# A change to a kernel

A Trainium2 kernel in raw Bass. Each change is traced through the code before it is run; then its result is given, and at the end why.

## The inputs

From the reference program:

~~~python
D_MODEL = 1024
BATCH = 1
SEQ = 512
DEPTH = 1
MIX_WIDTH = D_MODEL
CONV_WIDTH = MIX_WIDTH // 2
CONV_GROUPS = 8
CONV_K = 3
HGRN_WIDTH = MIX_WIDTH - CONV_WIDTH
HGRN_HEAD_DIM = 128
HGRN_HEADS = HGRN_WIDTH // HGRN_HEAD_DIM
CHUNK = 64
IN_COLS = 3 * CONV_WIDTH + 4 * HGRN_WIDTH
N_MEM = 256
MEM_HEADS = 4
MEM_HEAD_DIM = D_MODEL // MEM_HEADS
PEER_HEADS = 8
PEER_N_KEYS = 128
PEER_N_EXPERTS = PEER_N_KEYS * PEER_N_KEYS
PEER_DK = 128
PEER_TOPK = 16
PEER_BLOCK = 128
EPS = 1e-6
kernel_name = "hymba_conv_hgrn2_memxattn_peer"
_drawn_inputs = setup_inputs
def setup_inputs(seed: int = 0) -> dict:
    key = jax.random.key(seed)
    ks = jax.random.split(key, 24)
    f32 = jnp.float32
    L, D = DEPTH, D_MODEL
    def nrm(k, shape, scale):
        return jax.random.normal(k, shape, f32) * scale
    def gain(k, shape):
        return 1.0 + 0.02 * jax.random.normal(k, shape, f32)
    return {
        "x": jax.random.normal(ks[0], (BATCH, SEQ, D), f32),
        "mem": jax.random.normal(ks[1], (BATCH, N_MEM, D), f32),
        "mix_norm_w": gain(ks[2], (L, D)),
        "w_in": nrm(ks[3], (L, D, IN_COLS), D ** -0.5),
        "conv_w": nrm(ks[4], (L, CONV_K, CONV_WIDTH), CONV_K ** -0.5),
        "conv_norm_w": gain(ks[5], (L, CONV_WIDTH)),
        "hgrn_lb_logits": 0.1 * jax.random.normal(ks[6], (L + 1, HGRN_WIDTH), f32),
        "hgrn_norm_w": gain(ks[7], (L, HGRN_WIDTH)),
        "w_out": nrm(ks[8], (L, MIX_WIDTH, D), MIX_WIDTH ** -0.5),
        "xattn_norm_w": gain(ks[9], (L, D)),
        "mem_norm_w": gain(ks[10], (L, D)),
        "wq_mem": nrm(ks[11], (L, D, D), D ** -0.5),
        "wkv_mem": nrm(ks[12], (L, D, 2 * D), D ** -0.5),
        "wo_mem": nrm(ks[13], (L, D, D), D ** -0.5),
        "ffn_norm_w": gain(ks[14], (L, D)),
        "peer_w_query": nrm(ks[15], (L, D, PEER_HEADS * 2 * PEER_DK), D ** -0.5),
        "peer_sub_keys": nrm(ks[16], (L, PEER_HEADS, 2, PEER_N_KEYS, PEER_DK), PEER_DK ** -0.5),
        "peer_down": nrm(ks[17], (L, PEER_N_EXPERTS, D), D ** -0.5),
        "peer_up": nrm(ks[18], (L, PEER_N_EXPERTS, D), 0.5),
        "final_norm_w": gain(ks[19], (D,)),
    }
def setup_inputs(seed=0):
    import zlib
    import numpy as np
    out = dict(_drawn_inputs(seed))
    spreads = {}
    factors = {'hgrn_lb_logits': 4.178,
     'hgrn_norm_w': 3.102,
     'xattn_norm_w': 6.272,
     'mem_norm_w': 5.1,
     'final_norm_w': 8.062,
     'ffn_norm_w': 7.712}
    for name, (base, spread) in spreads.items():
        noise = np.random.default_rng([zlib.crc32(name.encode()), seed]).standard_normal(out[name].shape)
        drawn = base * np.exp(spread * noise) if base else spread * noise
        out[name] = __import__('jax').numpy.asarray(drawn.astype(out[name].dtype))
    for name, factor in factors.items():
        out[name] = (out[name] * factor).astype(out[name].dtype)
    return out
~~~

## The kernel

This version passes the check below. Parts that the changes do not touch are left out, as marked.

~~~python
from contextlib import ExitStack
import concourse.bass as bass
from concourse import mybir
F32 = mybir.dt.float32
F32R = mybir.dt.float32r
U32 = mybir.dt.uint32
ALU = mybir.AluOpType
ACT = mybir.ActivationFunctionType
AX_X = mybir.AxisListType.X
P = 128
D = 1024
KC = D // P
SEQ = 512
NT = SEQ // P
NM = 256
MT = NM // P
CW = 512
CC = CW // P
HH = 4
CH = 64
NCH = SEQ // CH
MH = 4
DH = D // MH
PH = 8
NK = 128
# ... lines 26 to 29 left out
FRONT = 84
AHEAD = 8
EARLY = AHEAD * 4 + 8
GT = 2
GROUPS = NK // GT
FIRST_D = EARLY // GT - 1
TB = 8
V_MIX, V_CONV, V_HGRN, V_LB0, V_LB1, V_ATT, V_MEM, V_FFN, V_CW = 0, 8, 12, 16, 20, 24, 32, 40, 48
NV = V_CW + 3 * CC
def build(nc, x_in, mem_in, vecs_in, final_in, front_w, keys_in, down_in, up_in, out, gate_dram, hid_dram):
    ctx = ExitStack()
    with ctx:
        def sem(name):
            return ctx.enter_context(nc.semaphore(name))
        KB = 256
        with ExitStack() as over:
# ... lines 46 to 50 left out
            hT_half = halves("hT", 60, [KC, SEQ], 60)
            up_half = halves("up", 140, [4, D], 92)
            wgt_half = halves("wgt", 172, [4, SEQ], 172)
            memT_half = halves("memT", 188, [KC, NM], 188)
        kept = ctx.enter_context(nc.sbuf_tensor("kept", [P, 44 * KB], F32))
        ctx.enter_context(nc.sbuf_tensor("under_w", [P, 16 * KB], F32))
        arena = ctx.enter_context(nc.sbuf_tensor("arena", [P, 146 * KB], F32))
        psum = ctx.enter_context(nc.psum_tensor("psum", [P, 8, 512], F32))
        def at(kb, n, *dims):
            where, kb = (kept, kb) if kb < 44 else (arena, kb - 60)
            a = where[:, int(kb * KB):int(kb * KB) + n]
            if len(dims) == 2:
                return a.rearrange("p (a b) -> p a b", a=dims[0])
            if len(dims) == 3:
                return a.rearrange("p (a b c) -> p a b c", a=dims[0], b=dims[1])
            return a
        x = at(0, NT * D, NT, D)
        vec = at(16, NV)
        ident = at(16.5, P)
        ones = at(17, P)
        iota = at(17.5, P)
        causal = at(18, P)
        fin_w = at(18.5, D)
        ss = at(22.5, 16)
        ms = at(22.5625, 16)
        rt = at(22.625, 16)
        rs = at(22.6875, 16)
# ... lines 78 to 97 stand in the diff
        S = at(92, HH * NCH * P, HH, NCH, P)
        sq = at(188, HH * SEQ, HH, SEQ)
        rinv = at(196, HH * SEQ, HH, SEQ)
        reset = at(204, SEQ)
        qT = at(108, KC * SEQ, KC, SEQ)
        prob = at(124, 2 * NT * NM, 2, NT, NM)
        pT = at(132, 2 * MT * SEQ, 2, MT, SEQ)
        qpT = at(108, 16 * SEQ, 16, SEQ)
        score = at(140, NT * 16 * NK, NT, 16 * NK)
# ... lines 107 to 118 left out
        esum = at(131.5, 16)
        hkT = at(132, 3 * SEQ, 3, SEQ)
        hid = [at(138, SEQ), at(204, SEQ)]
        hot = at(92, 2 * 2 * TB * P, 2, 2, TB * P)
# ... lines 123 to 129 stand in the diff
        block_used = sem("block_used")
        high_ready = sem("high_ready")
        low_ready = sem("low_ready")
        up_high, up_low = sem("up_high"), sem("up_low")
        consts = sem("consts")
# ... lines 135 to 142 stand in the diff
        ffnn = Norm("ffn", x, hn, hT_half, NT, V_FFN)
        bank_free = sem("bank_free")
        i_out, k_out, v_out = sem("i_out"), sem("k_out"), sem("v_out")
        i_done, v_done = sem("i_done"), sem("v_done")
        lb_diff, lb_exp = sem("lb_diff"), sem("lb_exp")
        exp_fqg, fg_ready, logf_ready, G_ready, expG_ready, qk_ready = (
            sem(n) for n in ("exp_fqg", "fg_ready", "logf_ready", "G_ready", "expG_ready", "qk_ready"))
        conv_sq, conv_sum, conv_root = (sem(n) for n in ("conv_sq", "conv_sum", "conv_root"))
        ke_tr, ke_out, a_done, a_ready = (sem(n) for n in ("ke_tr", "ke_out", "a_done", "a_ready"))
        u_done, u_used, s_ready, o_done, o_sq, o_sum, o_root = (
            sem(n) for n in ("u_done", "u_used", "s_ready", "o_done", "o_sq", "o_sum", "o_root"))
        mix_done, x_mixed = sem("mix_done"), sem("x_mixed")
        q_out, sc_done, sc_max, sc_exp, p_ready, p_tr, pT_out, ao_done, ao_out = (
            sem(n) for n in ("q_out", "sc_done", "sc_max", "sc_exp", "p_ready", "p_tr", "pT_out", "ao_done", "ao_out"))
        att_done, x_att = sem("att_done"), sem("x_att")
# ... lines 158 to 164 stand in the diff
        ld_hid = [sem(f"ld_hid{s}") for s in range(4)]
# ... lines 166 to 172 stand in the diff
        class Steps:
            def __init__(self, eng, own):
                self.eng, self.own, self.n = eng, own, 0
            def put(self, ins):
                ins.then_inc(self.own, 1)
                self.n += 1
            def end(self):
                self.eng.wait_ge(self.own, self.n)
# ... lines 181 to 185 left out
        def _(sp):
# ... lines 187 to 192 left out
            with sp.Fori(1, FRONT // RING) as r:
                for s in range(RING):
                    sp.wait_ge(low_ready, r * RING + (s + 1 - RING))
                    load_block(r * RING + s, s)
            with sp.Fori(0, EARLY // RING + 1) as r:
                for s in range(RING):
                    sp.wait_ge(low_ready, r * RING + (FRONT + s + 1 - RING))
                    load_down(r * RING + s, s)
# ... lines 201 to 208 stand in the diff
            for s in range(4):
                load_up(s, s)
            for s in range(2):
# ... lines 212 to 239 stand in the diff
            sp.wait_ge(out_stored, 16 * NT)
        @block.gpsimd
        def _(pool):
            step = Steps(pool, pool_step)
            nc.gpsimd.memset(ones, 1.0).then_inc(consts, 1)
            step(nc.gpsimd.memset(ident, 0.0))
# ... lines 246 to 250 left out
            nc.gpsimd.affine_select(out=causal[:, CH:P], in_=causal[:, CH:P], compare_op=ALU.is_ge, fill=0.0,
                                    base=-CH, pattern=[[0, P - CH]], channel_multiplier=1).then_inc(consts, 1)
# ... lines 253 to 255 left out
            nc.gpsimd.memset(reset.rearrange("p (c t) -> p c t", t=CH)[:, :, 0:1], 0.0).then_inc(consts, 1)
            def low(b, s):
                pool.wait_ge(high_ready, b + 1)
                nc.gpsimd.tensor_tensor(w_half[1][:, s % 2, :], ring[:, s, :], w_half[0][:, s % 2, :].bitcast(F32),
                                        ALU.subtract).then_inc(low_ready, 1)
            def low_up(i, s):
# ... lines 262 to 272 stand in the diff
            def both(i0, slot):
                for k in range(2):
                    low(i0 + (FRONT + 2 + k), (FRONT + slot + 2 + k) % 4)
                for k in range(2):
# ... lines 277 to 284 left out
        def _(act):
            act.dma_start(x, x_in.rearrange("(t p) d -> p t d", p=P)).then_inc(ld_x, 16)
            act.dma_start(vec, vecs_in).then_inc(ld_vec, 16)
            act.dma_start(mem, mem_in.rearrange("(t p) d -> p t d", p=P)).then_inc(ld_mem, 16)
            act.dma_start(fin_w, final_in.to_broadcast([P, D])).then_inc(ld_fin, 16)
# ... lines 290 to 302 stand in the diff
            def high_up(i, s, landed):
                act.wait_ge(ld_up[s], landed)
                nc.scalar.activation(up_half[0][:, s, :], uraw[:, s, :], ACT.Copy).then_inc(up_high, 1)
            def ahead(b):
                act.wait_ge(block_used, b + 1)
                high(b + 2, (b + 2) % 4, 16 * ((b + 2) // 4 + 1))
            act.wait_ge(ld_x, 16)
# ... lines 310 to 362 stand in the diff
            for h in range(HH):
                act.wait_ge(o_sum, h + 1)
                nc.scalar.activation(rinv[:, h, :], psum[:, h, :], ACT.Copy, scale=1.0 / P, bias=EPS)\
                    .then_inc(act_step, 1)
                act.wait_ge(act_step, 2 + h)
# ... lines 368 to 375 stand in the diff
            for h in range(MH):
                act.wait_ge(sc_max, h + 1)
                for t in range(NT):
                    bank = 2 * (h % 2) + t // 2
                    nc.scalar.activation(prob[:, h % 2, t, :], psum[:, bank, (t % 2) * NM:(t % 2 + 1) * NM], ACT.Exp,
                                         scale=DH ** -0.5, bias=nmx[:, 4 * (h % 2) + t:4 * (h % 2) + t + 1],
                                         accum_out=den[:, 4 * (h % 2) + t:4 * (h % 2) + t + 1]).then_inc(sc_exp, 1)
                for m in range(MT):
                    act.wait_ge(p_tr, MT * h + m + 1)
                    nc.scalar.activation(pT[:, h % 2, m, :], psum[:, 4 + m, :], ACT.Copy).then_inc(pT_out, 1)
                for c in range(2):
                    act.wait_ge(ao_done, 2 * h + c + 1)
                    nc.scalar.activation(hT_half[0][:, 2 * h + c, :], psum[:, 6 + c, :], ACT.Copy).then_inc(ao_high, 1)
# ... lines 389 to 396 stand in the diff
                    high(None, (s + 2) % 4, r * 16 + 16 * ((68 + s + 2) // 4 + 1))
                    nc.scalar.activation(qpT[:, bass.ds(r * 4 + s, 1), :], psum[:, s:s + 1, :], ACT.Copy)\
                        .then_inc(qp_out, 1)
# ... lines 400 to 403 left out
            def early(i, s, landed, used, slot_free, done):
                act.wait_ge(block_used, used)
# ... lines 406 to 429 left out
            for c in range(NCH):
                if c >= 2:
                    act.wait_ge(stored[c % 2], 16 * (c // 2))
                for k in range(CH // TB):
                    n = c * (CH // TB) + k
                    act.wait_ge(gate_done, n + 1)
                    nc.scalar.activation(
                        stage[:, c % 2, :, k * TB:(k + 1) * TB].rearrange("p i n -> p n i"),
# ... lines 438 to 444 stand in the diff
            for i in range(4):
                high_up(i, i, 16)
            with act.Fori(1, EARLY // 4) as r:
# ... lines 448 to 451 left out
            def both(i0, slot, landed, used, up_free, last=False):
                for k in range(2):
                    act.wait_ge(block_used, used + k)
# ... lines 455 to 475 left out
        def _(dve):
            step = Steps(dve, dve_step)
            dve.sem_inc(x_added, 4)
            def norm_rows(u, col):
                dve.wait_ge(u.sumsq, u.tiles)
                nc.vector.tensor_scalar(ms[:, col:col + u.tiles], ss[:, col:col + u.tiles], 1.0 / D, EPS,
                                        ALU.mult, ALU.add).then_inc(u.mean, 1)
                dve.wait_ge(u.root, 1)
                step(nc.vector.reciprocal(rs[:, col:col + u.tiles], rt[:, col:col + u.tiles]))
                for t in range(u.tiles):
                    nc.vector.tensor_scalar(u.dst[:, t, :], u.src[:, t, :], rs[:, col + t:col + t + 1], None, ALU.mult)\
# ... lines 487 to 501 stand in the diff
            nc.vector.tensor_tensor(lbm[:, 8:12], l1, lbm[:, 0:4], ALU.subtract).then_inc(lb_diff, 1)
            dve.wait_ge(lb_exp, 1)
            step(nc.vector.tensor_tensor(lbm[:, 12:16], lbm[:, 4:8], lbm[:, 8:12], ALU.add))
# ... lines 505 to 554 stand in the diff
                nc.vector.copy_predicated(
# ... lines 556 to 561 stand in the diff
                    u = psum[:, 2 * (h % 2) + n % 2, (n // 2) * P:(n // 2 + 1) * P]
                    if n == 0:
                        ins = nc.vector.tensor_copy(S[:, h, 1, :], u)
                    else:
                        ins = nc.vector.scalar_tensor_tensor(S[:, h, n + 1, :], S[:, h, n, :], decay[:, h, n:n + 1], u,
                                                             ALU.mult, ALU.add)
                    ins.then_inc(s_ready, 1)
                    dve.wait_ge(s_ready, h * (NCH - 1) + n + 1)
# ... lines 570 to 626 left out
            for t in range(NT):
# ... lines 628 to 655 left out
                step(nc.vector.reciprocal(esum[:, 8:16], esum[:, 0:8]))
                nc.vector.tensor_tensor(hk[:, 2, :].rearrange("p (h k) -> p h k", k=TK), ebest,
                                        esum[:, 8:16].rearrange("p (h k) -> p h k", k=1).to_broadcast([P, PH, TK]),
# ... lines 659 to 670 stand in the diff
                for s in range(2):
# ... lines 672 to 685 stand in the diff
                nc.vector.tensor_tensor(wgt_half[1][:, s, :], w, wgt_half[0][:, s, :].bitcast(F32), ALU.subtract)\
                    .then_inc(w_ready, 1)
            def accumulate(g):
# ... lines 689 to 692 left out
            dve.wait_ge(gate_done, SEQ // TB)
# ... lines 694 to 724 left out
        def _(pe):
            pe.wait_ge(consts, 5)
            def turn(u):
                pe.wait_ge(u.h, u.tiles)
                for k in range(KC):
                    if k >= 4:
                        pe.wait_ge(u.ready, k - 3)
                    for t in range(u.tiles):
                        ins = nc.tensor.transpose(psum[:, 4 + k % 4, t * P:(t + 1) * P], u.dst[:, t, k * P:(k + 1) * P], ident)
                    ins.then_inc(u.tr, 1)
# ... lines 735 to 738 left out
            def columns(b, s, rhs, n, bank):
                pe.wait_ge(low_ready, b + 1)
                for k in range(KC):
                    ins = three(psum[:, bank, 0:n], [w[:, s % 2, k * P:(k + 1) * P] for w in w_half],
                                [r[:, k, :] for r in rhs], k == 0, k == KC - 1)
                ins.then_inc(block_used, 1)
            def rows(b, lhs, banks, k0):
                pe.wait_ge(low_ready, b + 1)
                for j in range(2):
                    for n, bank in enumerate(banks):
                        ins = three(psum[:, bank, :], [a[:, k0 + j, n * P:(n + 1) * P] for a in lhs],
# ... lines 750 to 797 stand in the diff
                    lo = (n % 2) * CH
                    ins = nc.tensor.matmul(psum[:, 2 * (h % 2) + n % 2, (n // 2) * P:(n // 2 + 1) * P],
# ... lines 800 to 807 stand in the diff
                                     aT[:, h, t * P:(t + 1) * P], start=True, stop=False, skip_group_check=True)
                    for n in (2 * t, 2 * t + 1):
                        if n == 0:
                            continue
                        ins = nc.tensor.matmul(psum[:, 4 + h, n * CH:(n + 1) * CH], S[:, h, n, :],
                                               pQ[:, h, n * CH:(n + 1) * CH], start=False, stop=(n % 2 == 1),
                                               skip_group_check=True)
                ins.then_inc(o_done, 1)
# ... lines 816 to 818 left out
            def product(lhs, b0, done, first):
                for hf in range(2):
# ... lines 821 to 823 left out
                    pe.wait_ge(block_used, b0 + 4 * hf + 4)
                    pe.sem_inc(done, 1)
            product(hT_half, 44, mix_done, ((y_ready, KC), (y_ready, KC)))
            turn(attn)
            pe.wait_ge(attn.ready, KC)
            for b in range(KC):
                if b >= 4:
# ... lines 831 to 837 stand in the diff
                    for c in range(2):
                        ins = nc.tensor.matmul(psum[:, 2 * (h % 2) + t // 2, (t % 2) * NM:(t % 2 + 1) * NM],
# ... lines 840 to 845 stand in the diff
                        pe.wait_ge(pT_out, MT * (h - 1) + m + 1)
                    for t in range(NT):
                        ins = nc.tensor.transpose(psum[:, 4 + m, t * P:(t + 1) * P], prob[:, h % 2, t, m * P:(m + 1) * P], ident)
                    ins.then_inc(p_tr, 1)
                pe.wait_ge(pT_out, MT * (h + 1))
                for c in range(2):
                    if h:
                        pe.wait_ge(ao_out, 2 * (h - 1) + c + 1)
                    for m in range(MT):
                        ins = nc.tensor.matmul(psum[:, 6 + c, :], Vm[:, m, h * DH + c * P:h * DH + (c + 1) * P],
# ... lines 856 to 869 left out
            for b in range(16):
                if b >= 4:
                    pe.wait_ge(pk_out, b - 3)
                for j in range(4):
                    hp = 4 * (b % 4) + j
                    ins = nc.tensor.matmul(psum[:, 4 + b % 4, j * NK:(j + 1) * NK], qpT[:, hp, (b // 4) * P:(b // 4 + 1) * P],
# ... lines 876 to 932 left out
def kernel(**inputs):
# ... lines 934 to 936 left out
    def cols(w):
        return w.reshape(KC, P, -1, P).transpose(2, 1, 0, 3).reshape(-1, P, D)
    def rws(w):
        return w.reshape(4, 2, P, -1, 512).transpose(3, 0, 2, 1, 4).reshape(-1, P, D)
    def vec(v):
        return v.reshape(-1, P).T
    i = {k: np.asarray(v) for k, v in inputs.items()}
# ... lines 944 to 950 stand in the diff
        vec(i["mix_norm_w"][0]), vec(i["conv_norm_w"][0]), vec(i["hgrn_norm_w"][0]), vec(i["hgrn_lb_logits"][0]),
        vec(i["hgrn_lb_logits"][1]), vec(i["xattn_norm_w"][0]), vec(i["mem_norm_w"][0]), vec(i["ffn_norm_w"][0]),
        vec(i["conv_w"][0].reshape(-1))], axis=1))
    down = i["peer_down"][0].reshape(NK, P, KC, P).transpose(0, 3, 2, 1).reshape(NK, P, D)
    arrays = {
        "x_in": i["x"][0], "mem_in": i["mem"][0], "vecs_in": vecs, "final_in": i["final_norm_w"].reshape(1, D),
        "front_w": front, "keys_in": i["peer_sub_keys"][0].reshape(16, NK, P).transpose(2, 0, 1),
        "down_in": down, "up_in": i["peer_up"][0].reshape(NK, P, D)}
    arrays = {k: np.ascontiguousarray(v) for k, v in arrays.items()}
# ... lines 960 to 966 stand in the diff
    return r.results[0]["out"].reshape(1, SEQ, D)
~~~

## The check

Each version is built for the chip and then run in the instruction-level simulator with its race detector on. The run must end, and the outputs must be finite and agree with the reference within bounds. A version can fail by a data race, a semaphore race, a deadlock, NaN or inf, wrong values, a read of memory that it has not written, or a refusal by the build. The simulator fills memory that was never written with NaN and refuses most reads of bytes that still belong to an earlier tile.

## Change 1, to the kernel above

~~~diff
--- before.py
+++ after.py
@@ -78,20 +78,20 @@
         lbm = at(22.75, 32)
         lb, oml = lbm[:, 20:24], lbm[:, 24:28]
         decay = at(23, HH * NCH, HH, NCH)
+        gend = at(27.5, HH * NCH)
         mx, nmx, den, rden = (at(23.25 + 0.0625 * j, 16) for j in range(4))
         junk = at(23.5, D)
         ring = at(28, RING * D, RING, D)
         hn = at(92, NT * D, NT, D)
         proj = at(108, 24 * SEQ, 24, SEQ)
-        pB, pC, pV, pQ, pF, pG = (proj[:, 4 * j:4 * j + 4, :] for j in range(6))
+        pQ, pF, pG, pB, pC, pV = (proj[:, 4 * j:4 * j + 4, :] for j in range(6))
         iN = at(156, NT * CW, NT, CW)
         mem = at(164, MT * D, MT, D)
         KT = at(172, KC * NM, KC, NM)
         Vm = at(180, MT * D, MT, D)
         kk = at(92, HH * SEQ, HH, SEQ)
         G = at(100, HH * SEQ, HH, SEQ)
-        expD = at(60, HH * SEQ, HH, SEQ)
-        expN = at(68, HH * SEQ, HH, SEQ)
+        expN = at(164, HH * SEQ, HH, SEQ)
         csq = at(76, CC * SEQ, CC, SEQ)
         aT = pC
         keN = pV
@@ -123,7 +123,7 @@
         stage = at(140, 2 * P * CH, 2, P, CH)
         uraw = at(92, 4 * D, 4, D)
         wraw = at(108, 2 * SEQ, 2, SEQ)
-        gates = at(188, 4 * SEQ, 4, SEQ)
+        gates = at(188, 4 * SEQ, 2, NCH, GT * CH)
         hidr = at(196, 4 * SEQ, 4, SEQ)
         ld_x, ld_mem, ld_vec, ld_fin, ld_keys = (sem(n) for n in ("ld_x", "ld_mem", "ld_vec", "ld_fin", "ld_keys"))
         wt = [sem(f"weight_slot{s}") for s in range(RING)]
@@ -135,8 +135,8 @@
         class Norm:
             def __init__(self, name, src, dst, hT, tiles, gain):
                 self.src, self.dst, self.hT, self.tiles, self.gain = src, dst, hT, tiles, gain
-                self.sumsq, self.mean, self.root, self.h, self.tr, self.ready = (
-                    sem(f"{name}_{s}") for s in ("sumsq", "mean", "root", "h", "transposed", "ready"))
+                self.sumsq, self.mean, self.root, self.h, self.tr, self.high, self.ready = (
+                    sem(f"{name}_{s}") for s in ("sumsq", "mean", "root", "h", "transposed", "high", "ready"))
         mixn = Norm("mix", x, hn, hT_half, NT, V_MIX)
         memn = Norm("mem", mem, mem, memT_half, MT, V_MEM)
         attn = Norm("att", x, hn, hT_half, NT, V_ATT)
@@ -158,7 +158,7 @@
         qp_out, pk_done, pk_out = sem("qp_out"), sem("pk_done"), sem("pk_out")
         best_ready, e_ready, hk_ready, hk_tr, hkT_out = (
             sem(n) for n in ("best_ready", "e_ready", "hk_ready", "hk_tr", "hkT_out"))
-        hot_ready, gate_done, gate_out = (sem(n) for n in ("hot_ready", "gate_done", "gate_out"))
+        hot_eq, hot_ready, gate_done, gate_out = (sem(n) for n in ("hot_eq", "hot_ready", "gate_done", "gate_out"))
         stored = [sem(f"gates_stored{s}") for s in range(2)]
         ld_up = [sem(f"ld_up{s}") for s in range(4)]
         ld_gate = [sem(f"ld_gate{s}") for s in range(4)]
@@ -166,7 +166,7 @@
         hid_stored = [sem(f"hid_stored{s}") for s in range(2)]
         gelu_out, w_raw, w_high, w_ready, up_done, x_added = (
             sem(n) for n in ("gelu_out", "w_raw", "w_high", "w_ready", "up_done", "x_added"))
-        ao_high, conv_y, y_ready = sem("ao_high"), sem("conv_y"), sem("y_ready")
+        ao_high, y_ready = sem("ao_high"), sem("y_ready")
         fin_sq, fin_mean, fin_root, fin_y, out_stored = (
             sem(n) for n in ("fin_sq", "fin_mean", "fin_root", "fin_y", "out_stored"))
         dve_step, act_step, pool_step = sem("dve_step"), sem("act_step"), sem("pool_step")
@@ -201,8 +201,7 @@
             def load_up(i, s):
                 sp.dma_start(uraw[:, s, :], up_in[bass.ds(i, 1)].rearrange("b p n -> (b p) n")).then_inc(ld_up[s], 16)
             def load_gates(i, s):
-                sp.dma_start(gates[:, s, :], gate_dram[:, bass.ds(i, 1), :].rearrange("p a n -> p (a n)"))\
-                    .then_inc(ld_gate[s], 16)
+                sp.dma_start(gates[:, s], gate_dram[:, :, bass.ds(i * CH, GT * CH)]).then_inc(ld_gate[s], 16)
             def load_hid(i, s):
                 sp.dma_start(hidr[:, s, :], hid_dram[bass.ds(i, 1)].rearrange("b p n -> (b p) n")).then_inc(ld_hid[s], 16)
             sp.wait_ge(gate_done, SEQ // TB)
@@ -212,28 +211,32 @@
                 sp.wait_ge(stored[s], 16 * NT)
                 sp.wait_ge(hid_stored[s], 16 * EARLY // 2)
             for s in range(4):
-                load_gates(s, s)
+                if s % 2 == 0:
+                    load_gates(s, s // 2)
                 load_hid(s, s)
             with sp.Fori(1, EARLY // 4) as r:
                 for s in range(4):
                     sp.wait_ge(up_low, r * 4 + (s - 3))
                     load_up(r * 4 + s, s)
                     sp.wait_ge(w_ready, r * 4 + (s - 3))
-                    load_gates(r * 4 + s, s)
                     load_hid(r * 4 + s, s)
+                    if s % 2:
+                        load_gates(r * 4 + (s - 1), s // 2)
             with sp.Fori(EARLY // 4, NK // 4 - 1) as r:
                 for s in range(4):
                     sp.wait_ge(up_low, r * 4 + (s - 3))
                     load_up(r * 4 + s, s)
-                    sp.wait_ge(w_ready, r * 4 + (s - 3))
-                    load_gates(r * 4 + s, s)
+                    if s % 2:
+                        sp.wait_ge(w_ready, r * 4 + (s - 3))
+                        load_gates(r * 4 + (s - 1), s // 2)
                     sp.wait_ge(low_ready, r * 4 + (FRONT + s + 1))
                     load_down(r * 4 + (s + 4), s)
             for s in range(4):
                 sp.wait_ge(up_low, NK - 4 + (s - 3))
                 load_up(NK - 4 + s, s)
-                sp.wait_ge(w_ready, NK - 4 + (s - 3))
-                load_gates(NK - 4 + s, s)
+                if s % 2:
+                    sp.wait_ge(w_ready, NK - 4 + (s - 3))
+                    load_gates(NK - 5 + s, s // 2)
             for t in range(NT):
                 sp.wait_ge(fin_y, t + 1)
                 sp.dma_start(out[t * P:(t + 1) * P, :], hn[:, t, :]).then_inc(out_stored, 16)
@@ -262,11 +265,18 @@
                 pool.wait_ge(up_high, i + 1)
                 nc.gpsimd.tensor_tensor(up_half[1][:, s, :], uraw[:, s, :], up_half[0][:, s, :].bitcast(F32),
                                         ALU.subtract).then_inc(up_low, 1)
-            with pool.Fori(0, (FRONT + EARLY) // 4) as r:
+            with pool.Fori(0, (FRONT + 4 * AHEAD) // 4) as r:
                 for s in range(4):
                     low(r * 4 + s, s)
             for s in range(2):
-                low(FRONT + EARLY + s, s)
+                low(FRONT + 4 * AHEAD + s, s)
+            for c in range(NCH):
+                for n in range(c * (CH // TB), (c + 1) * (CH // TB)):
+                    rows = hot[:, n % 2, 1, :].rearrange("p (n j) -> p n j", n=TB)
+                    gate = hkT[:, 2, n * TB:(n + 1) * TB].rearrange("p (n j) -> p n j", j=1).to_broadcast([P, TB, P])
+                    pool.wait_ge(hot_eq, n + 1)
+                    nc.gpsimd.tensor_tensor(rows, rows, gate, ALU.mult).then_inc(hot_ready, 1)
+                low(FRONT + 4 * AHEAD + 2 + c, (2 + c) % 4)
             with pool.Fori(0, EARLY // 4) as r:
                 for s in range(4):
                     low_up(r * 4 + s, s)
@@ -290,13 +300,20 @@
             act.sem_inc(bank_free, 4)
             act.sem_inc(gelu_out, 2)
             act.sem_inc(gate_out, 2)
-            def norm(u, col):
+            def norm(u, col, added=None):
                 for t in range(u.tiles):
+                    if added is not None:
+                        act.wait_ge(added, NT + t + 1)
                     nc.scalar.activation(junk, u.src[:, t, :], ACT.Square, accum_out=ss[:, col + t:col + t + 1])\
                         .then_inc(u.sumsq, 1)
                     act.wait_ge(u.sumsq, t + 1)
                 act.wait_ge(u.mean, 1)
                 nc.scalar.activation(rt[:, col:col + u.tiles], ms[:, col:col + u.tiles], ACT.Sqrt).then_inc(u.root, 1)
+            def norm_high(u):
+                for k in range(KC):
+                    act.wait_ge(u.tr, k + 1)
+                    nc.scalar.activation(u.hT[0][:, k, :], psum[:, 4 + k % 4, 0:u.tiles * P], ACT.Copy,
+                                         scale=vec[:, u.gain + k:u.gain + k + 1]).then_inc(u.high, 1)
             def high(b, s, landed):
                 act.wait_ge(wt[s], landed)
                 nc.scalar.activation(w_half[0][:, s % 2, :], ring[:, s, :], ACT.Copy).then_inc(high_ready, 1)
@@ -310,53 +327,62 @@
             norm(mixn, 0)
             high(0, 0, 16)
             high(1, 1, 16)
+            act.wait_ge(ld_vec, 16)
+            norm_high(mixn)
+            act.wait_ge(lb_diff, 1)
+            nc.scalar.activation(lbm[:, 4:12], lbm[:, 4:12], ACT.Exp).then_inc(lb_exp, 1)
             act.wait_ge(ld_mem, 16)
             norm(memn, 4)
-            act.wait_ge(lb_diff, 1)
-            nc.scalar.activation(lbm[:, 4:12], lbm[:, 4:12], ACT.Exp).then_inc(lb_exp, 1)
-            with act.Fori(0, 6) as r:
+            with act.Fori(0, 3) as r:
                 for s in range(4):
                     act.wait_ge(block_used, r * 4 + (s + 1))
                     high(None, (s + 2) % 4, r * 16 + 16 * ((s + 2) // 4 + 1))
                     nc.scalar.activation(proj[:, bass.ds(r * 4 + s, 1), :], psum[:, s:s + 1, :], ACT.Copy)\
                         .then_inc(bank_free, 1)
-            act.wait_ge(bank_free, 28)
-            act.wait_ge(mixn.tr, KC)
-            for n, (a, b) in enumerate(((pF, pF), (G, pQ), (kk, pG))):
-                ahead(24 + n)
+            act.wait_ge(bank_free, 16)
+            for n, (a, b) in enumerate(((G, pQ), (kk, pG), (pF, pF))):
+                ahead(12 + n)
                 nc.scalar.activation(a, b, ACT.Exp, scale=-1.0).then_inc(exp_fqg, 1)
-            ahead(27)
+            ahead(15)
             act.wait_ge(i_done, 1)
             for t in range(NT):
                 nc.scalar.activation(iN[:, t, :], psum[:, 4 + t, :], ACT.Copy).then_inc(i_out, 1)
-            act.wait_ge(fg_ready, 1)
-            nc.scalar.activation(pF, pF, ACT.Ln).then_inc(logf_ready, 1)
-            for b in range(KC):
+            for b in range(12):
+                ahead(16 + b)
+                nc.scalar.activation(proj[:, 12 + b, :], psum[:, b % 4, :], ACT.Copy).then_inc(bank_free, 1)
+                if b == 1:
+                    norm_high(memn)
+                if b == 6:
+                    act.wait_ge(fg_ready, 1)
+                    nc.scalar.activation(pF, pF, ACT.Ln).then_inc(logf_ready, 1)
+                if b == 8:
+                    act.wait_ge(G_ready, 1)
+                    nc.scalar.activation(pF, G, ACT.Exp).then_inc(expG_ready, 1)
+                if b == 9:
+                    act.wait_ge(memn.tr, KC)
+                    nc.scalar.activation(expN, G, ACT.Exp, scale=-1.0).then_inc(expG_ready, 1)
+                if b == 10:
+                    act.wait_ge(G_ready, 2)
+                    nc.scalar.activation(G, G, ACT.Exp).then_inc(expG_ready, 1)
+            def keys_out(b):
                 ahead(28 + b)
                 nc.scalar.activation(KT[:, b, :], psum[:, b % 4, 0:NM], ACT.Copy).then_inc(k_out, 1)
-                if b == 5:
-                    act.wait_ge(G_ready, 1)
-                    nc.scalar.activation(pF, G, ACT.Exp).then_inc(expG_ready, 1)
-                if b == 6:
-                    nc.scalar.activation(expN, G, ACT.Exp, scale=-1.0).then_inc(expG_ready, 1)
-                if b == 7:
-                    act.wait_ge(G_ready, 2)
-                    nc.scalar.activation(expD, expD, ACT.Exp).then_inc(expG_ready, 1)
-            for hf in range(2):
-                for b in range(4):
-                    ahead(36 + 4 * hf + b)
-                act.wait_ge(v_done, hf + 1)
-                for t in range(MT):
-                    nc.scalar.activation(Vm[:, t, hf * 512:(hf + 1) * 512], psum[:, 4 + 2 * hf + t, :], ACT.Copy)\
-                        .then_inc(v_out, 1)
+            for h in range(HH):
+                act.wait_ge(ke_tr, h + 1)
+                nc.scalar.activation(keN[:, h, :], psum[:, h, :], ACT.Copy).then_inc(ke_out, 1)
+            for b in range(KC):
+                keys_out(b)
             act.wait_ge(conv_sum, 1)
             nc.scalar.activation(junk[:, 0:SEQ], psum[:, 4, :], ACT.Copy, scale=1.0 / CW, bias=EPS).then_inc(act_step, 1)
             act.wait_ge(act_step, 1)
             nc.scalar.activation(junk[:, SEQ:2 * SEQ], junk[:, 0:SEQ], ACT.Sqrt).then_inc(conv_root, 1)
-            for h in range(HH):
-                act.wait_ge(ke_tr, h + 1)
-                act.wait_ge(conv_y, 1)
-                nc.scalar.activation(keN[:, h, :], psum[:, h, :], ACT.Copy).then_inc(ke_out, 1)
+            for b in range(8):
+                ahead(36 + b)
+            act.wait_ge(v_done, 2)
+            for hf in range(2):
+                for t in range(MT):
+                    nc.scalar.activation(Vm[:, t, hf * 512:(hf + 1) * 512], psum[:, 4 + 2 * hf + t, :], ACT.Copy)\
+                        .then_inc(v_out, 1)
             for h in range(HH):
                 act.wait_ge(o_done, h + 1)
                 nc.scalar.activation(sq[:, h, :], psum[:, 4 + h, :], ACT.Square).then_inc(o_sq, 1)
@@ -368,8 +394,8 @@
                 nc.scalar.activation(rinv[:, h, :], rinv[:, h, :], ACT.Sqrt).then_inc(o_root, 1)
             for b in range(44, 52):
                 ahead(b)
-            act.wait_ge(x_mixed, 8)
-            norm(attn, 0)
+            norm(attn, 0, x_mixed)
+            norm_high(attn)
             for b in range(KC):
                 ahead(52 + b)
                 nc.scalar.activation(qT[:, b, :], psum[:, b % 4, :], ACT.Copy).then_inc(q_out, 1)
@@ -389,8 +415,8 @@
             act.dma_start(keysT, keys_in).then_inc(ld_keys, 16)
             for b in range(60, 68):
                 ahead(b)
-            act.wait_ge(x_att, 8)
-            norm(ffnn, 0)
+            norm(ffnn, 0, x_att)
+            norm_high(ffnn)
             with act.Fori(0, 4) as r:
                 for s in range(4):
                     act.wait_ge(block_used, r * 4 + (68 + s + 1))
@@ -438,7 +464,8 @@
                         psum[:, 2 * (n % 2):2 * (n % 2) + 2, :].rearrange("p b (n i) -> p (b n) i", i=P), ACT.Copy)\
                         .then_inc(gate_out, 1)
                 act.wait_ge(gate_out, (c + 1) * (CH // TB) + 2)
-                act.dma_start(gate_dram[:, :, c * CH:(c + 1) * CH], stage[:, c % 2]).then_inc(stored[c % 2], 16)
+                act.dma_start(gate_dram[:, c, :], stage[:, c % 2].rearrange("p i n -> p (i n)"))\
+                    .then_inc(stored[c % 2], 16)
                 early_at(4 * AHEAD + c)
             for s in range(2):
                 act.wait_ge(stored[s], 16 * NT)
@@ -487,15 +514,13 @@
                         .then_inc(u.h, 1)
             def norm_gain(u):
                 for k in range(KC):
-                    dve.wait_ge(u.tr, k + 1)
-                    gain, cols = vec[:, u.gain + k:u.gain + k + 1], psum[:, 4 + k % 4, 0:u.tiles * P]
-                    step(nc.vector.tensor_scalar(u.hT[0][:, k, :], cols, gain, None, ALU.mult))
-                    nc.vector.scalar_tensor_tensor(u.hT[1][:, k, :], cols, gain, u.hT[0][:, k, :].bitcast(F32),
+                    dve.wait_ge(u.high, k + 1)
+                    nc.vector.scalar_tensor_tensor(u.hT[1][:, k, :], psum[:, 4 + k % 4, 0:u.tiles * P],
+                                                   vec[:, u.gain + k:u.gain + k + 1], u.hT[0][:, k, :].bitcast(F32),
                                                    ALU.mult, ALU.subtract).then_inc(u.ready, 1)
             dve.wait_ge(ld_vec, 16)
             norm_rows(mixn, 0)
             norm_gain(mixn)
-            norm_rows(memn, 4)
             l0, l1 = vec[:, V_LB0:V_LB0 + HH], vec[:, V_LB1:V_LB1 + HH]
             step(nc.vector.tensor_tensor(lbm[:, 0:4], l0, l1, ALU.max))
             step(nc.vector.tensor_tensor(lbm[:, 4:8], l0, lbm[:, 0:4], ALU.subtract))
@@ -505,50 +530,46 @@
             step(nc.vector.reciprocal(lbm[:, 16:20], lbm[:, 12:16]))
             step(nc.vector.tensor_tensor(lb, lbm[:, 4:8], lbm[:, 16:20], ALU.mult))
             step(nc.vector.tensor_scalar(oml, lb, -1.0, 1.0, ALU.mult, ALU.add))
+            norm_rows(memn, 4)
+            norm_gain(memn)
             for n, (e, a) in enumerate(((G, pQ), (kk, pG))):
-                dve.wait_ge(exp_fqg, n + 2)
+                dve.wait_ge(exp_fqg, n + 1)
                 step(nc.vector.tensor_scalar(e, e, 1.0, None, ALU.add))
                 step(nc.vector.reciprocal(e, e))
                 step(nc.vector.tensor_tensor(a, a, e, ALU.mult))
+            dve.wait_ge(exp_fqg, 3)
             step(nc.vector.tensor_scalar(pF, pF, 1.0, None, ALU.add))
             step(nc.vector.reciprocal(pF, pF))
             for h in range(HH):
                 step(nc.vector.tensor_scalar(pF[:, h, :], pF[:, h, :], oml[:, h:h + 1], lb[:, h:h + 1],
                                              ALU.mult, ALU.add))
             nc.vector.tensor_scalar(kk, pF, -1.0, 1.0, ALU.mult, ALU.add).then_inc(fg_ready, 1)
-            norm_gain(memn)
             dve.wait_ge(consts, 5)
             dve.wait_ge(logf_ready, 1)
             for h in range(HH):
                 step(nc.vector.tensor_tensor_scan(G[:, h, :], reset, pF[:, h, :], 0.0, ALU.mult, ALU.add))
-            dve.wait_ge(i_done, 1)
-            nc.vector.tensor_copy(rs[:, 15:16], G[:, 0, 0:1]).then_inc(G_ready, 1)
             Gc = G.rearrange("p h (c t) -> p (h c) t", t=CH)
-            nc.vector.tensor_tensor(expD.rearrange("p h (c t) -> p (h c) t", t=CH),
-                                    Gc[:, :, CH - 1:CH].to_broadcast([P, HH * NCH, CH]), Gc, ALU.subtract)\
-                .then_inc(G_ready, 1)
-            dve.wait_ge(expG_ready, 1)
+            nc.vector.tensor_copy(gend.rearrange("p (c t) -> p c t", t=1), Gc[:, :, CH - 1:CH]).then_inc(G_ready, 1)
+            dve.wait_ge(G_ready, 1)
+            dve.wait_ge(expG_ready, 2)
+            nc.vector.tensor_tensor(Gc, gend.rearrange("p (c t) -> p c t", t=1).to_broadcast([P, HH * NCH, CH]), Gc,
+                                    ALU.subtract).then_inc(G_ready, 1)
             step(nc.vector.tensor_copy(decay, pF.rearrange("p h (c t) -> p h c t", t=CH)[:, :, :, CH - 1]))
             step(nc.vector.tensor_tensor(pQ, pQ, pF, ALU.mult))
+            step(nc.vector.tensor_tensor(expN, kk, expN, ALU.mult))
             dve.wait_ge(expG_ready, 3)
-            step(nc.vector.tensor_tensor(expN, kk, expN, ALU.mult))
-            nc.vector.tensor_tensor(expD, kk, expD, ALU.mult).then_inc(qk_ready, 1)
+            nc.vector.tensor_tensor(G, kk, G, ALU.mult).then_inc(qk_ready, 1)
+            dve.wait_ge(bank_free, 4 + 24)
+            dve.wait_ge(block_used, 28)
             for c in range(CC):
                 cw = [vec[:, V_CW + CC * j + c:V_CW + CC * j + c + 1] for j in range(3)]
-                y, u = pV[:, c, :], pC[:, c, :]
+                y, u = pF[:, c, :], pC[:, c, :]
                 step(nc.vector.tensor_tensor(u, u, pV[:, c, :], ALU.mult))
                 step(nc.vector.tensor_scalar(y, u, cw[2], None, ALU.mult))
                 step(nc.vector.scalar_tensor_tensor(y[:, 1:], u[:, :SEQ - 1], cw[1], y[:, 1:], ALU.mult, ALU.add))
                 step(nc.vector.scalar_tensor_tensor(y[:, 2:], u[:, :SEQ - 2], cw[0], y[:, 2:], ALU.mult, ALU.add))
                 step(nc.vector.tensor_tensor(y, y, pB[:, c, :], ALU.mult))
                 nc.vector.tensor_tensor(csq[:, c, :], y, y, ALU.mult).then_inc(conv_sq, 1)
-            dve.wait_ge(conv_root, 1)
-            step(nc.vector.reciprocal(junk[:, 0:SEQ], junk[:, SEQ:2 * SEQ]))
-            for c in range(CC):
-                step.put(nc.vector.scalar_tensor_tensor(pB[:, c, :], pV[:, c, :], vec[:, V_CONV + c:V_CONV + c + 1],
-                                                        junk[:, 0:SEQ], ALU.mult, ALU.mult))
-            step.end()
-            nc.vector.tensor_copy(rs[:, 14:15], rs[:, 15:16]).then_inc(conv_y, 1)
             step(nc.vector.memset(aT, 0.0))
             for h in range(HH):
                 dve.wait_ge(a_done, h + 1)
@@ -556,6 +577,12 @@
                     aT[:, h, :].rearrange("p (t c) -> p t c", c=P),
                     causal.bitcast(U32).rearrange("p (a c) -> p a c", a=1).to_broadcast([P, NT, P]),
                     psum[:, 4 + h, :].rearrange("p (t c) -> p t c", c=P)).then_inc(a_ready, 1)
+            dve.wait_ge(conv_root, 1)
+            step(nc.vector.reciprocal(junk[:, 0:SEQ], junk[:, SEQ:2 * SEQ]))
+            for c in range(CC):
+                step.put(nc.vector.scalar_tensor_tensor(pB[:, c, :], pF[:, c, :], vec[:, V_CONV + c:V_CONV + c + 1],
+                                                        junk[:, 0:SEQ], ALU.mult, ALU.mult))
+            step.end()
             for h in range(HH):
                 dve.wait_ge(u_done, h + 1)
                 for n in range(NCH - 1):
@@ -659,12 +686,13 @@
                                         ALU.mult).then_inc(hk_ready, 1)
                 dve.wait_ge(hkT_out, t + 1)
             def hots(n, s):
-                for j in range(TB):
-                    nc.vector.tensor_scalar(hot[:, s, 0, j * P:(j + 1) * P], iota, hkT[:, 0, bass.ds(n + j, 1)], None,
-                                            ALU.is_equal)
-                    ins = nc.vector.tensor_scalar(hot[:, s, 1, j * P:(j + 1) * P], iota, hkT[:, 1, bass.ds(n + j, 1)],
-                                                  hkT[:, 2, bass.ds(n + j, 1)], ALU.is_equal, ALU.mult)
-                ins.then_inc(hot_ready, 1)
+                for q in range(2):
+                    ins = nc.vector.tensor_tensor(
+                        hot[:, s, q, :].rearrange("p (n j) -> p n j", n=TB),
+                        iota.rearrange("p (n j) -> p n j", n=1).to_broadcast([P, TB, P]),
+                        hkT[:, q, bass.ds(n, TB)].rearrange("p (n j) -> p n j", j=1).to_broadcast([P, TB, P]),
+                        ALU.is_equal)
+                ins.then_inc(hot_eq, 1)
             for s in range(2):
                 hots(s * TB, s)
             with dve.Fori(1, SEQ // TB // 2) as r:
@@ -672,14 +700,16 @@
                     dve.wait_ge(gate_done, r * 2 + (s - 1))
                     hots(r * (2 * TB) + s * TB, s)
             def weigh(i, s, landed, spilled):
-                dve.wait_ge(ld_gate[s], landed)
+                dve.wait_ge(ld_gate[s // 2], landed)
                 if spilled:
                     dve.wait_ge(ld_hid[s], landed)
                 else:
                     dve.wait_ge(gelu_out, i + 3)
                 w = wraw[:, s % 2, :]
-                nc.vector.tensor_tensor(w, hidr[:, s, :] if spilled else hid[s % 2], gates[:, s, :], ALU.mult)\
-                    .then_inc(w_raw, 1)
+                nc.vector.tensor_tensor(
+                    w.rearrange("p (c n) -> p c n", n=CH),
+                    (hidr[:, s, :] if spilled else hid[s % 2]).rearrange("p (c n) -> p c n", n=CH),
+                    gates[:, s // 2, :, (s % 2) * CH:(s % 2 + 1) * CH], ALU.mult).then_inc(w_raw, 1)
                 dve.wait_ge(w_raw, i + 1)
                 nc.vector.tensor_copy(wgt_half[0][:, s, :], w).then_inc(w_high, 1)
                 dve.wait_ge(w_high, i + 1)
@@ -750,48 +780,49 @@
                                     [w[:, b % 2, j * 512:(j + 1) * 512] for w in w_half],
                                     k0 + j == 0, k0 + j == KC - 1)
                 ins.then_inc(block_used, 1)
+            def transposed_keys():
+                pe.wait_ge(qk_ready, 1)
+                pe.wait_ge(bank_free, 28)
+                for h in range(HH):
+                    for t in range(NT):
+                        ins = nc.tensor.transpose(psum[:, h, t * P:(t + 1) * P], G[:, h, t * P:(t + 1) * P], ident)
+                    ins.then_inc(ke_tr, 1)
             turn(mixn)
             pe.wait_ge(mixn.ready, KC)
-            with pe.Fori(0, 6) as r:
+            with pe.Fori(0, 3) as r:
                 for s in range(4):
                     pe.wait_ge(bank_free, r * 4 + (s + 1))
                     columns(r * 4 + s, s, hT_half, SEQ, s)
             for s in range(4):
-                rows(24 + s, hT_half, range(4, 8), 2 * s)
-            pe.wait_ge(block_used, 28)
+                rows(12 + s, hT_half, range(4, 8), 2 * s)
+            pe.wait_ge(block_used, 16)
             pe.sem_inc(i_done, 1)
-            pe.wait_ge(i_out, NT)
-            turn(memn)
+            for b in range(12):
+                pe.wait_ge(bank_free, 12 + b + 1)
+                columns(16 + b, b % 4, hT_half, SEQ, b % 4)
+                if b == 1:
+                    pe.wait_ge(i_out, NT)
+                    turn(memn)
+            transposed_keys()
+            for h in range(HH):
+                for t in range(NT):
+                    ins = nc.tensor.matmul(psum[:, 4 + h, t * P:(t + 1) * P], expN[:, h, t * P:(t + 1) * P],
+                                           pQ[:, h, t * P:(t + 1) * P], start=True, stop=True)
+                ins.then_inc(a_done, 1)
             pe.wait_ge(memn.ready, KC)
-            pe.wait_ge(bank_free, 28)
             for b in range(KC):
-                if b >= 4:
+                if b < 4:
+                    pe.wait_ge(ke_out, b + 1)
+                else:
                     pe.wait_ge(k_out, b - 3)
                 columns(28 + b, b, memT_half, NM, b % 4)
-            for hf in range(2):
-                for s in range(4):
-                    rows(36 + 4 * hf + s, memT_half, range(4 + 2 * hf, 6 + 2 * hf), 2 * s)
-                pe.wait_ge(block_used, 40 + 4 * hf)
-                pe.sem_inc(v_done, 1)
-            pe.wait_ge(v_out, 2 * MT)
+            pe.wait_ge(a_ready, HH)
             pe.wait_ge(conv_sq, CC)
             for c in range(CC):
                 ins = nc.tensor.matmul(psum[:, 4, :], ones, csq[:, c, :], start=(c == 0), stop=(c == CC - 1))
             ins.then_inc(conv_sum, 1)
-            pe.wait_ge(qk_ready, 1)
             pe.wait_ge(k_out, KC)
             for h in range(HH):
-                for t in range(NT):
-                    ins = nc.tensor.transpose(psum[:, h, t * P:(t + 1) * P], expD[:, h, t * P:(t + 1) * P], ident)
-                ins.then_inc(ke_tr, 1)
-            pe.wait_ge(conv_y, 1)
-            for h in range(HH):
-                for t in range(NT):
-                    ins = nc.tensor.matmul(psum[:, 4 + h, t * P:(t + 1) * P], expN[:, h, t * P:(t + 1) * P],
-                                           pQ[:, h, t * P:(t + 1) * P], start=True, stop=True)
-                ins.then_inc(a_done, 1)
-            for h in range(HH):
-                pe.wait_ge(ke_out, HH)
                 if h >= 2:
                     pe.wait_ge(s_ready, (h - 1) * (NCH - 1))
                 for n in range(NCH - 1):
@@ -800,8 +831,14 @@
                                            keN[lo:lo + CH, h, (n // 2) * P:(n // 2 + 1) * P],
                                            iN[lo:lo + CH, n // 2, h * P:(h + 1) * P], start=True, stop=True)
                 ins.then_inc(u_done, 1)
-            for h in range(HH):
-                pe.wait_ge(a_ready, h + 1)
+            pe.wait_ge(conv_root, 1)
+            for hf in range(2):
+                for s in range(4):
+                    rows(36 + 4 * hf + s, memT_half, range(4 + 2 * hf, 6 + 2 * hf), 2 * s)
+                pe.wait_ge(block_used, 40 + 4 * hf)
+                pe.sem_inc(v_done, 1)
+            pe.wait_ge(v_out, 2 * MT)
+            for h in range(HH):
                 pe.wait_ge(s_ready, (h + 1) * (NCH - 1))
                 for t in range(NT):
                     nc.tensor.matmul(psum[:, 4 + h, t * P:(t + 1) * P], iN[:, t, h * P:(h + 1) * P],
@@ -831,7 +868,7 @@
                     pe.wait_ge(q_out, b - 3)
                 columns(52 + b, b, hT_half, SEQ, b % 4)
             pe.wait_ge(q_out, KC)
-            for h in range(MH):
+            def scores(h):
                 if h >= 2:
                     pe.wait_ge(sc_exp, NT * (h - 1))
                 for t in range(NT):
@@ -840,6 +877,10 @@
                                                qT[:, 2 * h + c, t * P:(t + 1) * P], KT[:, 2 * h + c, :],
                                                start=(c == 0), stop=(c == 1), skip_group_check=True)
                 ins.then_inc(sc_done, 1)
+            scores(0)
+            for h in range(MH):
+                if h + 1 < MH:
+                    scores(h + 1)
                 pe.wait_ge(p_ready, NT * (h + 1))
                 for m in range(MT):
                     if h:
@@ -944,7 +985,8 @@
     w_in, wkv = i["w_in"][0], i["wkv_mem"][0]
     o0 = 3 * CW
     front = np.ascontiguousarray(np.concatenate([
-        cols(w_in[:, :o0 + 2 * CW]), cols(w_in[:, o0 + 3 * CW:]), rws(w_in[:, o0 + 2 * CW:o0 + 3 * CW]),
+        cols(w_in[:, o0:o0 + 2 * CW]), cols(w_in[:, o0 + 3 * CW:]), rws(w_in[:, o0 + 2 * CW:o0 + 3 * CW]),
+        cols(w_in[:, :o0]),
         cols(wkv[:, :D]), rws(wkv[:, D:]), rws(i["w_out"][0]), cols(i["wq_mem"][0]), rws(i["wo_mem"][0]),
         cols(i["peer_w_query"][0])]))
     vecs = np.ascontiguousarray(np.concatenate([
@@ -960,7 +1002,7 @@
     nc = bacc.Bacc("TRN2", target_bir_lowering=False, num_devices=1)
     args = [nc.dram_tensor(k, v.shape, mybir.dt.from_np(v.dtype), kind="ExternalInput").ap() for k, v in arrays.items()]
     args.append(nc.dram_tensor("out", (SEQ, D), F32, kind="ExternalOutput").ap())
-    args.append(nc.dram_tensor("gate_dram", (P, NK, SEQ), F32, kind="Internal").ap())
+    args.append(nc.dram_tensor("gate_dram", (P, NCH, NK * CH), F32, kind="Internal").ap())
     args.append(nc.dram_tensor("hid_dram", (EARLY, P, SEQ), F32, kind="Internal").ap())
     build(nc, *args)
     r = run_bass_kernel_spmd(nc, [arrays], core_ids=[0])
~~~

### Trace

1. The hunks in order.
 - Views: `gend` at 27.5 KB; `proj` reordered to pQ,pF,pG,pB,pC,pV; `expD` dropped; `expN` moved to 164; `gates` becomes [2, NCH, 128].
 - Semaphores: Norm gains `high`; `hot_eq` is new; `conv_y` goes.
 - SP: gates are loaded in pairs. Pool: low loop shortened, gate multiply added.
 - ACT: `norm_high`, a new front order, gate store layout.
 - DVE: `norm_gain`, HGRN order, conv y in pF, `hots`, `weigh`.
 - PE: new order, `scores` ahead by one. Host: weight order and the gate_dram shape.

2. Space. `gend` has 32 columns, 0.125 KB, so 27.5 to 27.625, below `ring` at 28. `junk` is 23.5 to 27.5. `decay` is 23 to 23.125. No overlap. `proj` at 108: pQ 108-116, pF 116-124, pG 124-132, pB 132-140, pC 140-148, pV 148-156. `iN` is 156-164, `expN` 164-172, `KT` 172-180, `Vm` 180-188.

3. Does `expN` at 164 overwrite `mem` (164-172) while it is live? memn normalises in place (src and dst `mem`), then `turn(memn)` transposes it. ACT writes expN at b == 9 after `act.wait_ge(memn.tr, KC)`, the last read of `mem`. Closed. `memT_half` at 188 and 196 overlaps `sq`, `rinv`; `sq` is written after o_done, later than the V rows. `reset` is at 204; memT halves take 8 KB each, ending at 204. Closed.

4. ACT order at start: norm(mixn), high 0 and 1, `norm_high(mixn)`, the lb Exp, norm(memn). DVE: norm_rows(mixn), norm_gain(mixn), lb_diff, lb_exp, norm_rows(memn), norm_gain(memn). PE `turn(mixn)` waits `u.ready, k - 3` for k>=4; ready follows high, which follows tr. No cycle. The high result is read by DVE after u.high k+1. ACT and DVE on one bank are ordered: high before DVE, PE after ready. `norm_high(mixn)` waits `ld_vec`.

5. Front loop. ACT Fori(0,3): block_used 1..12, bank_free reaches 4+12=16. `high` is for block b+2, slot (s+2)%4. PE block s waits bank_free r*4+s+1: for block 11, 12. Then rows 12..15 on banks 4-7. These banks held mixn transposes, and PE waited `mixn.ready, KC`. Rows use `w[:, b % 2]`. ACT `ahead(12..14)` waits block_used 13..15 and loads 14..16; `ahead(15)` loads 17. i_done after block_used 16. Does `exp` at n=0 read pQ complete? `act.wait_ge(bank_free, 16)` covers it. Order (G,pQ),(kk,pG),(pF,pF): G at 100-108 and kk at 92-100 overlay `hn` (92-108).
 Is hn still read? The old wait on mixn.tr went, but `norm_high(mixn)` already waited tr KC. Closed.

6. Blocks 16..27: PE waits bank_free 13+b, already 16 for b<=3, so banks 0-3 are free because the first 12 blocks are copied: b=0 at 13, b=4 at 17, i.e. the copy of block 16. ACT: copy b raises 17+b. b=4 writes bank 0 after copy 0. Good. Block 11's bank 3 is needed at b=3: bank_free 16, the 12th copy. Good. proj[:, 12+b] is pB, pC, pV; host order `cols(w_in[:, :o0])` gives the same B, C, V columns. First `cols(w_in[:, o0:o0+2*CW])` is q and f, then g, then i rows. Old order pV,pQ,pF,pG with i at o0+2CW agrees.
 PE at b==1: waits i_out 4, then turn(memn), which needs memn.h. ACT reaches norm_high(memn) after copy b==1 with ahead(17) waiting block_used 18, issued before turn. DVE reaches norm_gain(memn) before the exp_fqg waits. PE turn needs memn.ready 1..4, from DVE, whose norm_rows(memn) needs u.root. ACT did norm(memn) earlier. No cycle.

7. ACT b==6 waits fg_ready; DVE after norm_gain(memn) handles G, kk, pF. Exps 1..3 came earlier. `Ln` on pF, scan into G, after DVE finished the reciprocals in G. G_ready 1 is the gend copy. b==8: pF = exp(G); b==9: expN = exp(-G). DVE waits expG_ready 2 before overwriting G with gend-G, then G_ready 2; ACT b==10 exponentiates G in place. Could DVE starve ACT? The DVE chain needs logf (b=6), expG 2 (b=9), and expG 3 (b=10), none of which waits on later ACT work. PE continues b up to 11 on bank_free and low_ready, and at b == 1 also on i_out and the waits of turn(memn). High/low ring: ahead advances by blocks. Fine.
 Is Gc's read of G by scans complete at the gend copy? The scans are `step` waited. `dve.wait_ge(G_ready, 1)` orders gend. expN*kk reads kk; last G = kk*G. decay reads pF after expG_ready 2. G in-place with elementwise same index: legal.
 The scan with `reset`: zero at c starts gives G local per chunk, so gend is the chunk total. kk = 1-f. Right.

8. qk_ready increments after the final op; expN and pQ are step-waited. PE `transposed_keys` waits bank_free 28, reads G, writes banks 0-3 after copies. Does block_used use of b%4 conflict? no. a scores write banks 4-7, where memT transposes were. PE's `memn.ready` wait comes after these matmuls. Are banks 4-7 free of DVE reads then? qk_ready comes from DVE after norm_gain(memn) in DVE order, and ACT expG_ready 3 comes after norm_high(memn). qk_ready is put on a later DVE instruction's completion; DVE is strict FIFO, and steps wait on dve_step increments issued after norm_gain's last op. A completion of later FIFO ops follows that of the earlier one. Closed.

9. Conv. DVE waits bank_free 28 and block_used 28. y = pF: pF was last read by pQ*pF and decay, both stepped; ACT's Ln and Exp are done. csq at 76-84 overlays hT_half high (60-76) and low (76-92): block_used 28 says the last hT reader is done. a matmuls read expN and pQ, not pF. aT = pC memset follows conv's last use of u; the y chain is stepped. keN = pV: ACT writes keN after ke_tr, having dropped `conv_y`.
 Does ACT write keN while DVE reads `pV[:, c, :]` in conv? ACT: `act.wait_ge(ke_tr, h + 1)` then Copy into keN[:, h, :]. ke_tr follows qk_ready and bank_free 28. DVE after qk_ready does the conv, with `step(nc.vector.tensor_tensor(u, u, pV[:, c, :], ALU.mult))` for c = 0..3. Four serial chains of about six DVE ops of 512 columns. keN[:, 0] can be written after 4 transposes on PE. For h=3 ACT has perhaps four copies; DVE reads pV[:, 3] only after three chains of six ops. Is anything ordering them? ke_tr: PE waits qk_ready and bank_free. ACT between: nothing on conv_sq. The removed wait was `act.wait_ge(conv_y, 1)`. bank_free 28 is before both. So pV[:, 3] read by DVE and keN[:, 3] write by ACT have no edge.

10. Is keN still pV under the new code? Context lines read `aT = pC`, `keN = pV`, unchanged; pV is now proj[20:24]. A later rebinding is possible only in lines 98-106, of which `S`, `sq`, `rinv` are printed and none renames it. So the overlap stands: bytes 148-156. The race holds on every schedule for the detector, and by timing c=1..3 would also be corrupted.

11. Remaining places. After a scores, K columns on banks 0-3 wait ke_out b+1; keys_out comes after keN copies. conv_sum on bank 4 waits a_ready. S at 92-108 overlays kk and G: DVE writes S after u_done, PE later than transposes. V rows on bank 4 wait conv_root. Pool low count: 116 + 2 + 8 = 126 = 84+40+2, matching. `rows` name in Pool is a local. Gates: hot_eq n+1 awaited before multiply; DVE rewrites the slot after gate_done. Gate load i=2k reads GT*CH=128 columns, slot s//2; ld_gate[s//2] gets one increment per round, matching `landed`. First round: i=0,2 into slots 0,1. Reload of slot 0 at s=1 waits w_ready r*4-2, so blocks 4r-4 and 4r-3 are done. Closed. `scores(h+1)` on banks 2*(h%2) waits sc_exp NT*(h-1), fine.

12. Weighing: the riskiest finding is the unordered ACT write of keN against the DVE reads of pV, met early in the HGRN part. The other places close. A data race is the forecast, with wrong values as its sequel if the detector were absent.

Verdict before the run: it fails with a data race (chance of passing: 5 in 100).

### Result

The version failed with a data race.

~~~text
RaceCondition: Single-core race (core 0)
WRITE(arena) without proper synchronization with prior op READ(arena) which is DVE instruction #57, but this WRITE is only synchronized with DVE instructions through #56.
Prior Instruction I-2021 : DVE TensorTensor wait:S[block_used]>=28 out=[dt.float32@arena_set+20480:[[37376, 128], [1, 512]]] in=[dt.float32@arena_set+20480:[[37376, 128], [1, 512]], dt.float32@arena_set+22528:[[37376, 128], [1, 512]]] op=AluOpType.mult  update:S[dve_step]++1
Current Instruction I-843 : ACT Activation wait:S[ke_tr]>=1 out=[dt.float32@arena_set+22528:[[37376, 128], [1, 512]]] in=[dt.float32@psum_set:[[4096, 128], [1, 512]], 0, 1, 0] func=ActivationFunctionType.Copy  update:S[ke_out]++1
~~~

## Trying a fix

Step 9 found it. ACT I-843 writes keN[:, 0, :] knowing DVE only through #56; DVE #57, I-2021, reads those bytes as pV[:, 0, :]. With conv_y gone and `keN` still on `pV`, a repair needs a DVE-to-ACT edge after each head's read: conv_sq at h + 1 supplies it.

~~~diff
--- before.py
+++ after.py
@@ -370,4 +370,5 @@
             for h in range(HH):
                 act.wait_ge(ke_tr, h + 1)
+                act.wait_ge(conv_sq, h + 1)
                 nc.scalar.activation(keN[:, h, :], psum[:, h, :], ACT.Copy).then_inc(ke_out, 1)
             for b in range(KC):
~~~

conv_sq reaches h + 1 only after chain h has finished its multiply by pV[:, h, :], so each copy into keN follows the read of the same bytes. The convolution waits for bank_free 28 and block_used 28, both reached without any copy into keN, so no cycle forms. Later increments of conv_sq follow the counted ones on DVE. The remaining risk is a second fault in the rewritten gate path or in left-out lines. Chance of passing: 83 in 100.

The patched version passed the check.

The run confirms that the patch cures the fault under the check; the patched version was not run on a chip. `conv_sq` rises at the end of a whole chain, while the last read of `pV[:, c, :]` is the chain's first multiply, so each copy waits for slightly more than it needs. Copy h on ACT, and K column block h behind `ke_out`, now follow chain h of the convolution.

## Why change 1 failed

A wait orders only what preceded its increment: `qk_ready` is raised before the conv loop, so `ke_tr` cannot cover that loop's reads. Before the change `conv_y`, raised after the last conv read, protected them. On a chip (not run) the failing version can corrupt the conv input: the Trainium skill's architecture page says engines run in parallel and only semaphores order them. The rule comes from the code and the message.

The trace in hindsight. The forecast of a data race was right, and step 9 decided it. The named pair is h = 0 and c = 0, where step 9 argued from index 3; the same missing edge covers all four. Step 9 is false in "csq at 76-84 overlays hT_half high (60-76)": by the step's own ranges `csq` overlaps only the low half, 76 to 92; the lines that place the halves are left out. Step 10 is false in "possible only in lines 98-106": lines 107 to 118 are left out and could also rebind a name; the message settles that `keN` was still `pV`. Its claim that "c=1..3 would also be corrupted" is a timing guess, not run. Step 11 is false in "`scores(h+1)` on banks 2*(h%2) waits sc_exp NT*(h-1)": those are the banks and the wait of `scores(h)`. The call with h + 1 uses banks from 2*((h+1)%2) and, from h = 1 on, waits for NT*h, which still covers the last head on those banks. No second fault showed: the patched version passed with one added wait.

To carry over. When a change removes a wait, check each buffer that it protected, aliases such as `keN = pV` included, and find what the remaining waits cover at their increments.
